# A change to a kernel

A Trainium2 kernel in Tile. Each change is traced through the code before it is run; then its result is given, and at the end why.

## The inputs

From the reference program:

~~~python
D_MODEL = 1024
BATCH = 1
SEQ = 2048
DEPTH = 1
DEC_BATCH = 1
DEC_SEQ = 32
PAST_LEN = 512
CHUNK = 64
WINDOW = 128
WINDOW_CHUNKS = WINDOW // CHUNK
ATTN_WIDTH = D_MODEL // 2
SSM_WIDTH = D_MODEL - ATTN_WIDTH
HEAD_DIM = 64
N_HEADS = ATTN_WIDTH // HEAD_DIM
N_KV_HEADS = 2
GQA_REP = N_HEADS // N_KV_HEADS
SSM_CH = 16
SSM_GROUPS = SSM_WIDTH // SSM_CH
SSM_STATE = 64
D_FF = -(-8 * D_MODEL // (3 * 256)) * 256
ROPE_THETA = 10000.0
EPS = 1e-6
Q_COLS = N_HEADS * HEAD_DIM
KV_COLS = N_KV_HEADS * HEAD_DIM
IN_COLS = Q_COLS + 2 * KV_COLS + SSM_WIDTH
kernel_name = "hybrid_streaming_s5_swa_step"
~~~

The reference program's inputs, by name, type and shape:

~~~text
x_prompt: float32 [1, 2048, 1024]
x_sample: float32 [1, 32, 1024]
cache_k: float32 [1, 1, 128, 2, 64]
cache_v: float32 [1, 1, 128, 2, 64]
state_ssm: float32 [1, 1, 32, 64, 2]
c_prompt: float32 [1, 1024]
c_sample: float32 [1, 1024]
w_ada: float32 [1, 1024, 6144]
b_ada: float32 [1, 6144]
ln1_g: float32 [1, 1024]
w_in: float32 [1, 1024, 1280]
q_norm_g: float32 [1, 64]
k_norm_g: float32 [1, 64]
attn_sinks: float32 [1, 8]
ssm_A_re: float32 [1, 32, 64]
ssm_A_im: float32 [1, 32, 64]
ssm_log_dt: float32 [1, 32]
ssm_B_re: float32 [1, 32, 64, 16]
ssm_B_im: float32 [1, 32, 64, 16]
ssm_C_re: float32 [1, 32, 16, 64]
ssm_C_im: float32 [1, 32, 16, 64]
ssm_D: float32 [1, 512]
ssm_glu_w: float32 [1, 512, 512]
ssm_glu_b: float32 [1, 512]
attn_out_g: float32 [1, 512]
ssm_out_g: float32 [1, 512]
w_out: float32 [1, 1024, 1024]
ln2_g: float32 [1, 1024]
w_gate: float32 [1, 1024, 2816]
w_up: float32 [1, 1024, 2816]
w_down: float32 [1, 2816, 1024]
~~~

## The kernel

This version passes the check below. Parts that the changes do not touch are left out, as marked.

~~~python
import math
from contextlib import ExitStack
import concourse.bass as bass
import concourse.tile as tile
from concourse import mybir
from concourse._compat import with_exitstack
F32 = mybir.dt.float32
F32R = mybir.dt.float32r
I32 = mybir.dt.int32
AF = mybir.ActivationFunctionType
ALU = mybir.AluOpType
AX = mybir.AxisListType
MULT, ADD, SUB = ALU.mult, ALU.add, ALU.subtract
D = 1024
KD = D // 128
SEQ = 2048
DEC = 32
NPT = SEQ // 128
NT = NPT + 1
NTOK = SEQ + DEC
HD = 64
NH = 8
QC = 512
KVC = 128
QKV = QC + 2 * KVC
INC = QKV + 512
FF = 2816
KF = FF // 128
EPS = 1e-6
G = 32
LC = 8
NCH = SEQ // LC
NSC = DEC // LC
# ... lines 34 to 39 stand in the diff
    ctx: ExitStack, tc: tile.TileContext,
    x_prompt, x_sample, cache_k, cache_v, state_ssm, c_prompt, c_sample,
    w_ada, b_ada, ln1_g, w_in, q_norm_g, k_norm_g, attn_sinks,
    ssm_A_re, ssm_A_im, ssm_log_dt, ssm_B_re, ssm_B_im, ssm_C_re, ssm_C_im,
    ssm_D, ssm_glu_w, ssm_glu_b, attn_out_g, ssm_out_g, w_out,
    ln2_g, w_gate, w_up, w_down, c_pack, c_rope,
    y_prompt, y_sample, k_prompt, v_prompt, ssm_prompt, k_sample, v_sample, ssm_sample,
    dbg=None, upto="F",
):
    nc = tc.nc
    V, A, P, PE, SP = nc.vector, nc.scalar, nc.gpsimd, nc.tensor, nc.sync
    dbg = dbg or {}
    def tt(e, out, a, b, op):
        e.tensor_tensor(out, a, b, op=op)
    def ts(e, out, a, s1, s2=None, op0=MULT, op1=ADD):
        if s2 is None:
            e.tensor_scalar(out, a, s1, None, op0=op0)
        else:
            e.tensor_scalar(out, a, s1, s2, op0=op0, op1=op1)
    def stt(out, a, s, b, op0, op1):
        V.scalar_tensor_tensor(out, a, s, b, op0=op0, op1=op1)
    def act(out, a, func=AF.Copy, **kw):
        A.activation(out, a, func, **kw)
    def f(a):
        return a.bitcast(F32)
    def cp(e, out, a):
        if e is A:
            act(out, a)
        else:
            e.tensor_copy(out, a)
    def split(hi, lo, src, eh, el):
        cp(eh, hi, src)
        tt(el, lo, src, f(hi), SUB)
    def mm(out, lhsT, rhs, start, stop):
        PE.matmul(out, lhsT, rhs, start=start, stop=stop)
    def mm3(out, ah, al, bh, bl, start, stop):
        mm(out, ah, bh, start, False)
        mm(out, ah, bl, False, False)
        mm(out, al, bh, False, stop)
    const = ctx.enter_context(tc.tile_pool(name="const", bufs=1))
# ... lines 80 to 87 stand in the diff
    gr_d = dram.tile([2, 5, D], F32, name="gr_d")
    kp_d = dram.tile([16, G, 256], F32, name="kp_d")
    hT_d = dram.tile([len(LATE), 2, 128, KD * 128], F32, name="hT_d")
    cpk = const.tile([128, 514], F32, name="cpk")
    ident = cpk[:, 0:128]
    jrot = cpk[:, 128:256]
# ... lines 94 to 105 stand in the diff
    sh2 = const.tile([128, 8, 2], F32, name="sh2")
    r8 = const.tile([128, G], F32, name="r8")
    zh = const.tile([128, G, 2], F32, name="zh")
    nsink = const.tile([128, 4], F32, name="nsink")
    nsinks = const.tile([128, 2], F32, name="nsinks")
    r2 = const.tile([128, NT], F32, name="r2")
    small = const.tile([16, G], F32, name="small")
    qin = ExitStack()
    pq = qin.enter_context(tc.tile_pool(name="pq", bufs=1, reuse_waits="tile"))
    pqt = qin.enter_context(tc.tile_pool(name="pqt", bufs=1, reuse_waits="tile"))
    ain = ExitStack()
    pqs = ain.enter_context(tc.tile_pool(name="pqs", bufs=2, space=bass.MemoryType.PSUM, reuse_waits="tile"))
    def qbank(nm="qp"):
        return pqs.tile([128, 512], F32, tag="q", name=nm)
    def kbank(nm="kp"):
        return pqs.tile([128, 512], F32, tag="k", name=nm, bufs=1)
    pa = ain.enter_context(tc.tile_pool(name="pa", bufs=1))
    px = ain.enter_context(tc.tile_pool(name="px", bufs=1))
    pst1 = ain.enter_context(tc.tile_pool(name="pst1", bufs=2, space=bass.MemoryType.PSUM))
    psu = ain.enter_context(tc.tile_pool(name="psu", bufs=1, space=bass.MemoryType.PSUM))
    psb = ain.enter_context(tc.tile_pool(name="psb", bufs=1, space=bass.MemoryType.PSUM))
    def bank(shape, dt=F32, nm="bg"):
        return psb.tile(shape, dt, tag="bg", name=nm)
    def abank(shape, dt=F32, nm="ad"):
        return psb.tile(shape, dt, tag="ad", name=nm)
    def tbank(shape, dt=F32, nm="tr"):
        return pst1.tile(shape, dt, tag="tr", name=nm)
    def advance(g, n=1):
        for _ in range(n):
            if next(g, None) is None:
                return
    pp = ain.enter_context(tc.tile_pool(name="pp", bufs=1, reuse_waits="tile"))
    p0 = tc.tile_pool(name="p0", bufs=1, reuse_waits="tile")
    pz = p0.__enter__()
    csl = px.tile([128, D], F32, tag="xg", name="csl", bufs=3)[0:2]
# ... lines 141 to 144 left out
    cth = px.tile([128, D], F32, tag="xg", name="cth", bufs=3)[0:2]
    act(cth, csl, AF.Tanh, scale=0.5)
# ... lines 147 to 172 left out
    def x_load(j):
        if j >= NT:
            return
        x = px.tile([128, D], F32, tag="xg", name="xg", bufs=3)
        if j < NPT:
            SP.dma_start(x, x_prompt[0, j * 128:(j + 1) * 128])
        else:
            P.memset(x, 0.0)
            SP.dma_start(x[0:DEC], x_sample[0])
        xt[j] = x
    def x_steps(p):
        tl = [j for j in (2 * p, 2 * p + 1) if j < NT]
        xs = []
        hs = [px.tile([128, 2, KD, 128], F32R, tag=t, name=t, bufs=2) for t in ("hh", "hl")]
        rs = px.tile([128, 3, 2], F32, tag="rs", name="rs", bufs=2)
# ... lines 188 to 198 left out
    def ada_vectors(i, row, getbank):
        which, half = divmod(i, 2)
        pb = getbank([128, 4, 2], nm="adv")
        for q in range(4):
            mm(pb[:, q], row[:, q * 128:(q + 1) * 128], sel, True, True)
        ks = slice(half * 4, half * 4 + 4)
        if which in (0, 3):
            V.tensor_copy((sh1 if which == 0 else sh2)[:, ks], pb)
        else:
            gv = vecs[:, 0:8] if which == 1 else vecs[:, 8:16]
            stt((sc1 if which == 1 else sc2)[:, ks], pb, 1.0,
                gv[:, ks].unsqueeze(2).to_broadcast([128, 4, 2]), ADD, MULT)
    def ada_first():
# ... lines 212 to 239 stand in the diff
    def ada_blocks(blocks, el):
        todo = [(i, k) for i in blocks for k in range(KD)]
        wfs, whl, acc = {}, {}, {}
        def load(n):
            if n < len(todo):
                i, k = todo[n]
                wf = psx.tile([128, 512], F32, tag="wf", name="adw", bufs=3)
                SP.dma_start(wf, w_ada[0, k * 128:(k + 1) * 128, i * 512:(i + 1) * 512])
                wfs[n] = wf
        def cut(n):
            if n < len(todo):
                wh = psx.tile([128, 512], F32R, tag="wh", name="adh", bufs=2)
                wl = psx.tile([128, 512], F32R, tag="wl", name="adl", bufs=2)
# ... lines 253 to 285 left out
    ek = pa.tile([128, 2, 9, 16], F32, name="ek")
# ... lines 287 to 289 left out
        def tmp(shape, tag, nm, bufs=1):
            return pp.tile(shape, F32, tag=tag, name=nm, bufs=bufs)
# ... lines 292 to 359 left out
        rr = scr()
# ... lines 361 to 403 left out
        for _ in range(3):
# ... lines 405 to 486 left out
        hr, hi = (ehi[:, i, q].unsqueeze(2).to_broadcast([128, 16, 16]) for i in range(2))
# ... lines 488 to 506 left out
        def lb(x, k0, k1, step=1):
# ... lines 508 to 514 left out
        def put(sp, o, w=128):
# ... lines 516 to 534 left out
        kb = bank([16, 4, 128], nm="kb")
# ... lines 536 to 556 left out
        pb = bank([128, 4, 128], nm="pbv")
# ... lines 558 to 563 left out
        for sp, o in ((sh, 768), (sl, 960)):
# ... lines 565 to 586 left out
    xg = x_steps(0)
    bg2 = ssm_background()
    ada_first()
    wuh = pa.tile([128, KD, 512], F32R, name="wuh")
    wul = pa.tile([128, KD, 512], F32R, name="wul")
    for k in range(KD):
        wf = wur[k // 4][:, k % 4]
# ... lines 594 to 600 stand in the diff
        for k in range(KD):
            for h in range(2):
                cs = slice(h * 384, (h + 1) * 384)
                wf = psx.tile([128, 512], F32, tag="wf", name="wqf", bufs=3)[:, 0:384]
                SP.dma_start(wf, w_in[0, k * 128:(k + 1) * 128, cs])
                split(wqh[k][:, cs], wql[k][:, cs], wf, A, V if k % 2 else P)
                yield 1
    gq = pq.tile([128, 2, 128], F32, name="gq")
    for i, gn in enumerate((q_norm_g, k_norm_g)):
# ... lines 610 to 614 left out
    psx = ain.enter_context(tc.tile_pool(name="psx", bufs=1, reuse_waits="tile"))
# ... lines 616 to 620 left out
    def qkv_steps(j, h):
# ... lines 622 to 629 left out
            rb = pqt.tile([128, 512], F32, tag="rb", name="rb")[:, 0:w]
# ... lines 631 to 644 left out
        sq = pqt.tile([128, 640], F32, tag="sq", name="sq")
        act(sq[:, 0:512], qp, AF.Square)
        act(sq[:, 512:640], kp[:, 0:128], AF.Square)
        ms = pqt.tile([128, 3, 10], F32, tag="ms", name="ms")
# ... lines 649 to 655 left out
        SP.dma_start(qkv_d[j * 128:j * 128 + n], o[0:n])
        if j == NPT - 1:
            SP.dma_start(k_prompt[0, 0].rearrange("t h d -> t (h d)"), o[:, 512:640])
            SP.dma_start(v_prompt[0, 0].rearrange("t h d -> t (h d)"), o[:, 640:768])
        if j == NPT:
            SP.dma_start(k_sample[0, 0].rearrange("t h d -> t (h d)"), o[0:n, 512:640])
            SP.dma_start(v_sample[0, 0].rearrange("t h d -> t (h d)"), o[0:n, 640:768])
# ... lines 663 to 669 stand in the diff
        cp(A, us, ub)
        SP.dma_start(u_d[j * 128:j * 128 + n], us[0:n])
    def proj_steps(j):
        h = ht.pop(j)
        if j in LATE:
            for i in range(2):
                SP.dma_start(hT_d[LATE.index(j), i], f(h[i]).rearrange("p k n -> p (k n)"))
# ... lines 677 to 689 left out
    for _ in xg:
        pass
    for p in range((NT + 1) // 2):
        xg = x_steps(p + 1) if 2 * p + 2 < NT else iter(())
# ... lines 694 to 703 left out
        for _ in xg:
            pass
    for _ in bg1:
        pass
    for _ in bg2:
# ... lines 709 to 725 left out
    class Flow:
        def __init__(self, make, n, width, lag):
            self.make, self.n, self.width, self.lag = make, n, width, lag
            self.next, self.live = 0, []
        def step(self, limit=10 ** 6):
            if (self.next < min(self.n, limit) and len(self.live) < self.width
                    and (not self.live or self.live[-1][1] >= self.lag)):
                self.live.append([self.make(self.next), 0, self.next])
                self.next += 1
            for g in list(self.live):
                g[1] += 1
                if next(g[0], None) is None:
                    self.live.remove(g)
            return bool(self.live) or self.next < self.n
        def done(self):
# ... lines 741 to 746 stand in the diff
    def mbank(shape, dt=F32, nm="mb", tag="mb", bufs=2):
        return bs1.tile(shape, dt, tag=tag, name=nm, bufs=bufs)
    gsm = pss.tile([128, NSC, G], F32, name="gsm", bufs=1)
    xf1 = pss.tile([128, 2, G], F32, name="xf1", bufs=1)
    xf2 = pss.tile([128, 2, G], F32, name="xf2", bufs=1)
    GB = 8
    bt_ = {}
    def ssm_batch(b):
# ... lines 755 to 761 stand in the diff
            cp(A, us[:, h].rearrange("c g l h -> c l g h"), ur_.rearrange("c l (g h) -> c l g h", h=16))
# ... lines 763 to 776 stand in the diff
            SP.dma_start(ec[64 * h:64 * h + 64], e_d[g])
        Th, Tl, M1h, M1l, M2h, M2l = (sm[:, 128 * i:128 * i + 128] for i in range(6))
        up = mbank([128, XC], nm="up")
        yield 1
        for b in range(2):
            PE.transpose(up[:, 128 * b:128 * b + 128], us[:, b, gi_].rearrange("c l h -> c (l h)"), ident)
# ... lines 783 to 800 left out
        xs = []
        for i, (e, xf) in enumerate(((P, xf1), (P if g % 2 else V, xf2))):
# ... lines 803 to 805 left out
            xh, xl = part(f"xh{i}"), part(f"xl{i}")
            split(xh, xl, x, A, V)
            xs.append((xh, xl))
        yield 1
        y = mbank([128, XC], nm="y", tag="y")
        mm3(y, Th, Tl, uh, ul, True, False)
# ... lines 812 to 830 stand in the diff
    def ssm_start(g):
# ... lines 832 to 838 stand in the diff
        fd.step()
# ... lines 840 to 927 stand in the diff
                         attn_sinks[0:1].rearrange("o (a b) -> o a b", b=2)[:, :, h].to_broadcast([64, 4]))
        SP.dma_start(nsinks[32 * h:32 * h + 32, :],
# ... lines 930 to 941 stand in the diff
        act(hi, kf.unsqueeze(2).to_broadcast([n, 2, 2, HD]))
        tt(V, ks[0:n, :, 1], kf.unsqueeze(2).to_broadcast([n, 2, 2, HD]), f(hi), SUB)
        kb = bbank([128, 4, 128], F32R, nm="kb")
# ... lines 945 to 966 stand in the diff
                PE.transpose(pt[:, kb, i * 128:(i + 1) * 128], pbuf[:, kv * npair + i, kb * 128:kb * 128 + 128], ident)
# ... lines 968 to 999 stand in the diff
            qb = bbank([128, 4, 128], F32R, nm="qb")
            for i in range(4):
                PE.transpose(qb[:, i, 0:n], qs[0:n, hb * 4 + i], identr[0:n, 0:n])
# ... lines 1003 to 1011 stand in the diff
            vpt = [vprev[0], vcur]
# ... lines 1013 to 1120 stand in the diff
        h2s[sb] = h2
        for pr in range(3 if sb == 3 else 2):
            xs, nt, n, s, c0 = [], 2, 128, 0, pr * 256
            if pr == 2:
                nt, n, s, c0 = 1, DEC, 1, 512
            t0 = 4 * sb + 2 * pr
            for j in range(nt):
                x = ph2.tile([128, D], F32, tag="xf", name="xf", bufs=2)
                SP.dma_start(x[0:n], x1_d[(t0 + j) * 128:(t0 + j) * 128 + n])
                xs.append(x)
            yield 1
# ... lines 1132 to 1170 stand in the diff
    pf2 = ctx.enter_context(tc.tile_pool(name="pf2", bufs=2, reuse_waits="tile"))
    fs1 = ctx.enter_context(tc.tile_pool(name="fs1", bufs=7, space=bass.MemoryType.PSUM, reuse_waits="tile"))
    def fbank(shape, dt=F32, nm="fb"):
# ... lines 1174 to 1180 stand in the diff
        wl = pf2.tile([128, D], F32R, tag="fl", name="fl", bufs=3)
        a, b = src.shape[1:]
        SP.dma_start(wf.rearrange("p (a b) -> p a b", a=a), src)
        split(wh, wl, wf, A, V)
        return wh.rearrange("p (a b) -> p a b", a=a), wl.rearrange("p (a b) -> p a b", a=a)
    def ffn_block(sb):
        last = sb == 3
        ncol = 512 + (DEC if last else 0)
        h2h, h2l = h2s.pop(sb)
        hg = h2_steps(sb + 1, fhbank) if sb < 3 else iter(())
# ... lines 1191 to 1209 left out
        cols = [(128 * i, 0, 128) for i in range(4)]
# ... lines 1211 to 1226 left out
                xr = pf2.tile([128, 512], F32, tag="xr", name="xr")
# ... lines 1228 to 1233 left out
        for _ in hg:
# ... lines 1235 to 1262 left out
def kernel(**inputs):
# ... lines 1264 to 1271 left out
    for name in _INS + ["c_pack", "c_rope"]:
        a = _np.ascontiguousarray(inputs[name] if name in inputs else consts[name])
        arrays[f"in_{name}_dram"] = a
        args.append(nc.dram_tensor(f"in_{name}_dram", a.shape, _mybir.dt.from_np(a.dtype), kind="ExternalInput").ap())
    for i, shape in enumerate(_OUTS):
        args.append(nc.dram_tensor(f"out_{i}_dram", shape, F32, kind="ExternalOutput").ap())
# ... lines 1278 to 1281 left out
~~~

## The check

Each version is built for the chip and then run in the instruction-level simulator with its race detector on. The run must end, and the outputs must be finite and agree with the reference within bounds. A version can fail by a data race, a semaphore race, a deadlock, NaN or inf, wrong values, a read of memory that it has not written, or a refusal by the build. The simulator fills memory that was never written with NaN and refuses most reads of bytes that still belong to an earlier tile. Tile gives a tile its slot at its first write; tiles of one tag take their slots in the order in which the code first writes them, while other ready work may be reordered; a deadlock over slots is found when the kernel is built.

## Change 1, to the kernel above

~~~diff
--- before.py
+++ after.py
@@ -34,6 +34,9 @@
 XC = NCH + 1 + NSC + 1
 SM = 1152
 MAGIC = 12582912.0
+CB = 3
+NATT = 6
+ASTART = 0
 LATE = [0, 1, 2, 3, 4, 5]
 @with_exitstack
 def hybrid_kernel(
@@ -80,8 +83,8 @@
     dram = ctx.enter_context(tc.tile_pool(name="dram", bufs=1, space=bass.MemoryType.DRAM))
     qkv_d = dram.tile([NTOK, QKV], F32, name="qkv_d")
     u_d = dram.tile([NTOK, 512], F32, name="u_d")
-    g_d = dram.tile([NTOK, 512], F32, name="g_d")
-    att_d = dram.tile([NTOK, 512], F32, name="att_d")
+    gt_d = dram.tile([512, LC, NCH], F32, name="gt_d")
+    gs_d = dram.tile([DEC, 512], F32, name="gs_d")
     x1_d = dram.tile([NTOK, D], F32, name="x1_d")
     sm_d = dram.tile([G, 128, SM], F32, name="sm_d")
     e_d = dram.tile([G, HD, 2, XC], F32, name="e_d")
@@ -94,12 +97,16 @@
     sel = cpk[0:5, 256:258]
     selb = [cpk[0:5, 258 + 128 * s:386 + 128 * s] for s in range(2)]
     identr = const.tile([128, 128], F32R, name="identr")
-    mhalf = const.tile([128, 1], F32, name="mhalf")
+    cols = const.tile([128, 8], F32, name="cols")
+    mhalf, ones, epsv = cols[:, 0:1], cols[:, 2:4], cols[:, 4:6]
     V.memset(mhalf, -0.5)
+    V.memset(ones, 1.0)
+    V.memset(epsv[:, 0:1], EPS)
+    V.memset(epsv[:, 1:2], 4.0 * EPS)
     def rpow(out, ss, n, eps, scr):
         ts(P, scr, ss, 1.0 / n, eps)
         tt(P, out, scr, mhalf[0:scr.shape[0]].to_broadcast(list(scr.shape)), ALU.pow)
-    vecs = const.tile([128, 24], F32, name="vecs")
+    vecs = const.tile([128, 28], F32, name="vecs")
     sc1 = const.tile([128, 8, 2], F32, name="sc1")
     sh1 = const.tile([128, 8, 2], F32, name="sh1")
     sc2 = const.tile([128, 8, 2], F32, name="sc2")
@@ -212,28 +219,33 @@
         acc = [qbank(), qbank(), kbank()]
         acc.append(psu.tile([128, 512], F32, tag="ub", name="adf"))
         rows = [pz.tile([5, 512], F32, name=f"adr{i}") for i in range(4)]
-        for i in range(4):
-            SP.dma_start(rows[i][4:5], b_ada[0:1, i * 512:(i + 1) * 512])
         for k in range(KD):
+            if k == 3:
+                for i in range(4):
+                    SP.dma_start(rows[i][4:5], b_ada[0:1, i * 512:(i + 1) * 512])
+            if k == 7:
+                x_load(0)
+                x_load(1)
+                advance(xg)
             for i in (2, 3, 0, 1):
                 wf = wq_tile("wqh" if k % 2 else "wql", 2 * (k // 2 % 2) * 2 + i, F32)[:, 0:512]
                 wh = pz.tile([128, 512], F32R, tag="adfh", name="adfh", bufs=2)
                 wl = pz.tile([128, 512], F32R, tag="adfl", name="adfl", bufs=2)
                 SP.dma_start(wf, w_ada[0, k * 128:(k + 1) * 128, i * 512:(i + 1) * 512])
-                split(wh, wl, wf, A, P if i == 1 else V)
+                split(wh, wl, wf, A, V)
                 mm(acc[i], cst[:, k], wh, k == 0, False)
                 mm(acc[i], cst[:, k], wl, False, k == KD - 1)
-        x_load(0)
-        x_load(1)
-        vrow = pz.tile([24, 128], F32, name="vrow")
+        vrow = pz.tile([28, 128], F32, name="vrow")
         SP.dma_start(vrow[0:8], ln1_g[0].rearrange("(k p) -> k p", p=128))
         SP.dma_start(vrow[8:16], ln2_g[0].rearrange("(k p) -> k p", p=128))
         SP.dma_start(vrow[16:20], attn_out_g[0].rearrange("(k p) -> k p", p=128))
         SP.dma_start(vrow[20:24], ssm_out_g[0].rearrange("(k p) -> k p", p=128))
-        pv = tbank([128, 24])
-        PE.transpose(pv, vrow, ident[0:24, 0:24])
+        SP.dma_start(vrow[24:28], ssm_glu_b[0].rearrange("(k p) -> k p", p=128))
+        pv = tbank([128, 28])
+        PE.transpose(pv, vrow, ident[0:28, 0:28])
         V.tensor_copy(vecs, pv)
-        advance(xg, 2)
+        ts(V, vecs[:, 24:28], vecs[:, 24:28], 0.5)
+        advance(xg)
         for i in (2, 3, 0, 1):
             V.tensor_copy(rows[i][0:4], acc[i][0:4])
             ada_vectors(i, rows[i], tbank)
@@ -594,7 +606,7 @@
         SP.dma_start(wf, w_in[0, k * 128:(k + 1) * 128, QKV:INC])
         split(wuh[:, k], wul[:, k], wf, A, V if k % 2 else P)
         advance(xg)
-        advance(bg2)
+    advance(bg2, 8)
     wqh, wql = ([wq_tile(t, k) for k in range(KD)] for t in ("wqh", "wql"))
     x_load(2)
     def wq_steps():
@@ -663,7 +675,7 @@
         yield 1
     def u_steps(j, h):
         n = 128 if j < NPT else DEC
-        ub = psu.tile([128, 512], F32, tag="ub", name="ub")
+        ub = qbank() if j in LATE else psu.tile([128, 512], F32, tag="ub", name="ub")
         yield from product(ub, h, [wuh[:, k] for k in range(KD)], [wul[:, k] for k in range(KD)], 0, 512)
         yield 1
         us = psx.tile([128, 512], F32, tag="us", name="us")
@@ -741,6 +753,8 @@
             return min([g[2] for g in self.live], default=self.next)
     pqs = qin.enter_context(tc.tile_pool(name="pqs", bufs=1, space=bass.MemoryType.PSUM, reuse_waits="tile"))
     pdh = qin.enter_context(tc.tile_pool(name="pdh", bufs=2, reuse_waits="tile"))
+    ptop = ExitStack()
+    pat = ptop.enter_context(tc.tile_pool(name="pat", bufs=1, reuse_waits="tile", side="right"))
     sin = ExitStack()
     pss = sin.enter_context(tc.tile_pool(name="pss", bufs=4, reuse_waits="tile", side="right"))
     bs1 = sin.enter_context(tc.tile_pool(name="bs1", bufs=1, space=bass.MemoryType.PSUM, reuse_waits="tile", side="right"))
@@ -755,7 +769,6 @@
         c0 = slice(128 * b, 128 * b + 128)
         us = pss.tile([128, 2, GB, LC, 16], F32, tag="us", name="us", bufs=2)
         uss = pss.tile([6, GB, LC, 16], F32, tag="uss", name="uss", bufs=2)
-        go = pss.tile([128, 2, LC, 128], F32, tag="go", name="go", bufs=2)
         for h in range(2):
             ur_ = pss.tile([128, LC, 128], F32, tag="ur", name="ur", bufs=2)
             SP.dma_start(ur_, u_d[h * 1024:(h + 1) * 1024, c0].rearrange("(c l) d -> c l d", l=LC))
@@ -763,14 +776,14 @@
         usr = pss.tile([128, LC, 128], F32, tag="ur", name="usr", bufs=2)[0:6]
         V.memset(usr, 0.0)
         SP.dma_start(usr[1:5], u_d[SEQ:NTOK, c0].rearrange("(c l) d -> c l d", l=LC))
-        P.tensor_copy(uss.rearrange("c g l h -> c l g h"), usr.rearrange("c l (g h) -> c l g h", h=16))
-        bt_[b] = (us, uss, go)
+        cp(A, uss.rearrange("c g l h -> c l g h"), usr.rearrange("c l (g h) -> c l g h", h=16))
+        bt_[b] = (us, uss)
     def part(t, dt=F32R):
         return pss.tile([128, XC], dt, tag=t, name=t)
     def ssm_group(g):
         b_, gi_ = divmod(g, GB)
-        us, uss, go = bt_[b_]
-        sm = pss.tile([128, SM], F32R, tag="sm", name="sm", bufs=3)
+        us, uss = bt_[b_]
+        sm = pss.tile([128, SM], F32R, tag="sm", name="sm", bufs=4)
         SP.dma_start(f(sm), sm_d[g])
         ec = pss.tile([128, 2, XC], F32, tag="ec", name="ec")
         for h in range(2):
@@ -812,19 +825,9 @@
         mm3(y, M1h, M1l, *xs[0], False, False)
         mm3(y, M2h, M2l, *xs[1], False, True)
         g2 = t
-        act(g2, y, AF.Square, scale=math.sqrt(0.044715))
-        stt(g2, g2, 1.0, y, ADD, MULT)
-        act(g2, g2, AF.Tanh, scale=math.sqrt(2.0 / math.pi))
-        stt(g2, g2, 1.0, y, ADD, MULT)
-        yield 1
-        gp = mbank([128, 2, 128], nm="gp")
-        for b in range(2):
-            PE.transpose(gp[:, b], g2[:, 128 * b:128 * b + 128], ident)
-        cp(A, go[:, :, :, 16 * gi_:16 * gi_ + 16], gp.rearrange("p b (l h) -> p b l h", l=LC))
-        if gi_ == GB - 1:
-            for h in range(2):
-                SP.dma_start(g_d[h * 1024:(h + 1) * 1024, 128 * b_:128 * b_ + 128].rearrange("(c l) d -> c l d", l=LC),
-                             go[:, h])
+        act(g2, y, AF.Gelu_apprx_tanh)
+        yield 1
+        SP.dma_start(gt_d[16 * g:16 * g + 16].rearrange("h l c -> l h c"), g2[:, 0:256])
         P.tensor_copy(gsm[:, :, g], g2[:, 257:261])
         yield 1
     ssm_batch(0)
@@ -832,7 +835,7 @@
         if g % GB == 2 and g // GB < 3:
             ssm_batch(g // GB + 1)
         return ssm_group(g)
-    fm = Flow(ssm_start, G, 5, 1)
+    fm = Flow(ssm_start, G, 6, 1)
     fd = Flow(deferred, len(LATE), 1, 0)
     fm.step()
     while fm.step() and fd.step():
@@ -840,88 +843,16 @@
     while fd.step():
         pass
     qin.close()
-    cw = ExitStack()
-    pcw = cw.enter_context(tc.tile_pool(name="pcw", bufs=1, reuse_waits="tile"))
-    pct = tc.tile_pool(name="pct", bufs=2, reuse_waits="tile")
-    pcs = pct.__enter__()
-    woh = [pcw.tile([128, D], F32R, name=f"woh{k}") for k in range(KD)]
-    wol = [pcw.tile([128, D], F32R, name=f"wol{k}") for k in range(KD)]
-    glh = pcw.tile([128, 4, 512], F32R, name="glh")
-    gll = pcw.tile([128, 4, 512], F32R, name="gll")
-    glb = pcw.tile([128, 512], F32, name="glb")
-    SP.dma_start(glb, ssm_glu_b[0:1, :].to_broadcast([128, 512]))
-    def gate_rows(which, pool, tmp, getbank):
-        gb = pool.tile([128, 2, D], F32, name=f"gb{which}")
-        grow = tmp.tile([5, D], F32, name=f"grow{which}", bufs=1)
-        SP.dma_start(grow, gr_d[which])
-        for s in range(2):
-            for h in range(2):
-                b = getbank([128, 512])
-                mm(b, selb[s], grow[:, h * 512:(h + 1) * 512], True, True)
-                cp(A, gb[:, s, h * 512:(h + 1) * 512], b)
-        return gb
-    g1b = gate_rows(0, pcw, pcs, mbank)
-    def c_weights():
-        yield 1
-        for k in range(4):
-            wf = pcs.tile([128, 512], F32, tag="cwf", name="cwf")
-            SP.dma_start(wf, ssm_glu_w[0, k * 128:(k + 1) * 128])
-            split(glh[:, k], gll[:, k], wf, A, V)
-            yield 1
-        for k in range(KD):
-            for h in range(2):
-                hs_ = slice(h * 512, (h + 1) * 512)
-                wf = pcs.tile([128, 512], F32, tag="cwf", name="cwf")
-                SP.dma_start(wf, w_out[0, k * 128:(k + 1) * 128, hs_])
-                act(woh[k][:, hs_], wf, scale=vecs[:, 16 + k:17 + k])
-                stt(wol[k][:, hs_], wf, vecs[:, 16 + k:17 + k], f(woh[k][:, hs_]), MULT, SUB)
-            yield 1
-    cg = c_weights()
-    n = 0
-    while fm.step():
-        n += 1
-        if n % 3:
-            advance(cg)
-    for _ in cg:
-        pass
-    gsp = mbank([128, 128], nm="gsp")
-    PE.transpose(gsp, gsm.rearrange("p c g -> p (c g)"), ident)
-    gss = pcs.tile([128, 128], F32, name="gss", bufs=1)
-    V.tensor_copy(gss, gsp)
-    for c in range(NSC):
-        SP.dma_start(g_d[SEQ + LC * c:SEQ + LC * c + LC].rearrange("l (g h) -> g l h", h=16),
-                     gss[32 * c:32 * c + 32].rearrange("g (l h) -> g l h", l=LC))
-    fp = mbank([128, 64], nm="fp")
-    mm(fp, ident, xf1.rearrange("p s g -> p (s g)"), True, False)
-    mm(fp, jrot, xf2.rearrange("p s g -> p (s g)"), False, True)
-    fsb = pcs.tile([128, 64], F32, name="fsb", bufs=1)
-    V.tensor_copy(fsb, fp)
-    fp2 = mbank([64, 128], nm="fp2")
-    PE.transpose(fp2, fsb, ident)
-    fin = pcs.tile([64, HD, 2], F32, name="fin", bufs=1)
-    V.tensor_copy(fin.rearrange("g p t -> g t p"), fp2.rearrange("g (t p) -> g t p", t=2))
-    SP.dma_start(ssm_prompt[0, 0], fin[0:32])
-    SP.dma_start(ssm_sample[0, 0], fin[32:64])
-    pct.__exit__(None, None, None)
-    sin.close()
-    if upto == "B":
-        cw.close()
-        return
-    cin = ExitStack()
-    pc1 = cin.enter_context(tc.tile_pool(name="pc1", bufs=1, reuse_waits="tile"))
-    pc2 = cin.enter_context(tc.tile_pool(name="pc2", bufs=2, reuse_waits="tile"))
-    cs1 = cin.enter_context(tc.tile_pool(name="cs1", bufs=2, space=bass.MemoryType.PSUM, reuse_waits="tile"))
-    def cbank(shape, dt=F32, nm="cb"):
-        return cs1.tile(shape, dt, tag="cb", name=nm, bufs=4)
-    bbank = cbank
-    def obank(shape, dt=F32, nm="co"):
-        return cs1.tile(shape, dt, tag="co", name=nm, bufs=1)
     bin_ = ExitStack()
-    pb_ = bin_.enter_context(tc.tile_pool(name="pb", bufs=1, reuse_waits="tile", side="right"))
-    pb2 = bin_.enter_context(tc.tile_pool(name="pb2", bufs=2, reuse_waits="tile", side="right"))
-    as2 = bin_.enter_context(tc.tile_pool(name="as2", bufs=1, space=bass.MemoryType.PSUM, reuse_waits="tile", side="right"))
-    def vbank():
-        return as2.tile([128, 2, 256], F32, tag="ops", name="ops")
+    pb_ = bin_.enter_context(tc.tile_pool(name="pb", bufs=1, reuse_waits="tile"))
+    pb2 = bin_.enter_context(tc.tile_pool(name="pb2", bufs=2, reuse_waits="tile"))
+    as2 = bin_.enter_context(tc.tile_pool(name="as2", bufs=2, space=bass.MemoryType.PSUM, reuse_waits="tile"))
+    turn, CBANK = [0], []
+    def bbank(shape, dt=F32, nm="ab"):
+        turn[0] += 1
+        if CBANK and turn[0] % 3:
+            return CBANK[0](shape, dt, nm)
+        return as2.tile(shape, dt, tag="ab", name=nm)
     for h in range(4):
         if h < 2:
             SP.dma_start(nsink[64 * h:64 * h + 64, :],
@@ -930,12 +861,9 @@
                      attn_sinks[0:1].rearrange("o (a b) -> o a b", b=4)[:, :, h].to_broadcast([32, 2]))
     ts(V, nsink, nsink, -1.0)
     ts(V, nsinks, nsinks, -1.0)
-    kts = pb_.tile([128, 4, 160], F32R, name="kts")
     pe_ = [pb_.tile([128, 4, 256], F32, name=f"pbuf{o}") for o in range(2)]
-    psm = pb_.tile([128, 2, 256], F32, name="psm")
     P.memset(pe_[0][:, :, 192:256], 0.0)
     P.memset(pe_[1][:, :, 0:64], 0.0)
-    P.memset(psm[:, :, 160:256], 0.0)
     def kv_split(kf, vf, dst, n):
         ks = pb2.tile([128, 2, 2, 2, HD], F32R, tag="ks", name="ks", bufs=1)
         hi = ks[0:n, :, 0]
@@ -945,22 +873,28 @@
         for i in range(4):
             PE.transpose(kb[:, i, 0:n], ks[0:n, i // 2, i % 2].rearrange("t a d -> t (a d)"), identr[0:n, 0:n])
         cp(A, dst, f(kb[:, :, 0:n]))
-        vs = pb2.tile([128, 2, 128], F32R, tag="vs", name="vs", bufs=4)
-        split(vs[0:n, :, 0:64], vs[0:n, :, 64:128], vf, A, P)
+        vs = pb2.tile([128, 2, 2, 2, HD], F32R, tag="vs", name="vs", bufs=4)
+        hi = vs[0:n, :, 0]
+        act(hi, vf.unsqueeze(2).to_broadcast([n, 2, 2, HD]))
+        tt(P, vs[0:n, :, 1], vf.unsqueeze(2).to_broadcast([n, 2, 2, HD]), f(hi), SUB)
         return vs
-    def softmax(sp, pbuf, lo, hi, m, ns):
-        st_ = pb2.tile([128, 5, 4], F32, tag="st", name="st")
-        nm, sm_, ek = st_[:, 0, 0:m], st_[:, 1, 0:m], st_[:, 2, 0:m]
-        V.tensor_reduce(nm, sp[:, 0:m, lo:hi], AX.X, ALU.max, negate=True)
+    def softmax(sp, pbuf, lo, hi, ns):
+        m = sum(x.shape[1] for x in sp)
+        mk = m // len(sp)
+        st_ = pb2.tile([128, 3, 4], F32, tag="st", name="st")
+        nm, sm_, ek = (st_[:, i, 0:m] for i in range(3))
+        for kv, x in enumerate(sp):
+            V.tensor_reduce(nm[:, kv * mk:kv * mk + mk], x[:, :, lo:hi], AX.X, ALU.max, negate=True)
         tt(V, nm, nm, ns, ALU.min)
         for i in range(m):
-            act(pbuf[:, i, lo:hi], sp[:, i, lo:hi], AF.Exp, bias=nm[:, i:i + 1], accum_out=sm_[:, i:i + 1])
+            act(pbuf[:, i, lo:hi], sp[i // mk][:, i % mk, lo:hi], AF.Exp, bias=nm[:, i:i + 1], accum_out=sm_[:, i:i + 1])
         tt(V, ek, nm, ns, SUB)
         act(ek, ek, AF.Exp)
         tt(V, sm_, sm_, ek, ADD)
         V.reciprocal(sm_, sm_)
         tt(P, pbuf[:, 0:m, lo:hi], pbuf[:, 0:m, lo:hi], sm_.unsqueeze(2).to_broadcast([128, m, hi - lo]), MULT)
-    def pv_part(pbuf, vlist, kbs, npair, ncol, ob, kv):
+    def p_split(pbuf, kbs, npair, kv):
+        nc_ = npair * 128
         pt = bbank([128, 2, 256], nm="pt")
         for i in range(npair):
             for kb in kbs:
@@ -968,32 +902,35 @@
         th = pb2.tile([128, 2, 256], F32R, tag="th", name="th")
         tl = pb2.tile([128, 2, 256], F32R, tag="tl", name="tl")
         k0, k1 = kbs[0], kbs[-1] + 1
-        split(th[:, k0:k1, 0:ncol], tl[:, k0:k1, 0:ncol], pt[:, k0:k1, 0:ncol], A, V)
-        n = 2 * len(kbs)
-        c = 0
-        for kb in kbs:
-            kn = vlist[kb][1]
-            for x in (th, tl):
-                mm(ob[:, kv, 0:ncol], vlist[kb][0][0:kn, kv], x[0:kn, kb, 0:ncol], c == 0, c == n - 1)
-                c += 1
-    def att_out(osb, n, row0):
-        at = pb2.tile([128, NH, HD], F32, tag="at", name="at")
-        for hb in range(2):
-            tb_ = bbank([128, 4, 128], nm="ob")
-            for i in range(4):
-                PE.transpose(tb_[0:n, i], osb[:, hb * 4 + i, 0:n], ident)
-            V.tensor_reduce(at[0:n, hb * 4:hb * 4 + 4], tb_[0:n].rearrange("t h (a d) -> t h d a", a=2), AX.X, ADD)
-        SP.dma_start(att_d[row0:row0 + n], at[0:n].rearrange("t h d -> t (h d)"))
+        split(th[:, k0:k1, 0:nc_], tl[:, k0:k1, 0:nc_], pt[:, k0:k1, 0:nc_], A, V)
+        return th, tl
+    def p_values(parts, vlist, kbs, npair, out):
+        w = npair * 128
+        ob = bbank([128, 2 * w], nm="ob")
+        n = 3 * len(kbs)
+        for kv in range(2):
+            th, tl = parts[kv]
+            c = 0
+            for kb in kbs:
+                vs, kn = vlist[kb]
+                vh, vl = (vs[0:kn, kv, i].rearrange("t a d -> t (a d)") for i in range(2))
+                for a, b in ((vh, th), (vl, th), (vh, tl)):
+                    mm(ob[:, kv * w:kv * w + w], a, b[0:kn, kb, 0:w], c == 0, c == n - 1)
+                    c += 1
+        obv = ob.rearrange("p (m x q) -> p m x q", m=4, x=2)
+        for x in range(2):
+            cp(V if x else A, out[64 * x:64 * x + 64], obv[64 * x:64 * x + 64, :, x])
     vprev = [None, None]
+    atts = {}
     def attention_tile(j):
         n = 128 if j < NPT else DEC
-        qkv = pb2.tile([128, QKV], F32, tag="qkv", name="qkv")
+        qkv = pb2.tile([128, QKV], F32, tag="qkv", name="qkv", bufs=1)
         SP.dma_start(qkv[0:n], qkv_d[j * 128:j * 128 + n])
         yield 1
         qs = pb2.tile([128, NH, 128], F32R, tag="qs", name="qs", bufs=1)
         qv = qkv[0:n, 0:512].rearrange("p (h d) -> p h d", d=HD)
         split(qs[0:n, :, 0:64], qs[0:n, :, 64:128], qv, A, P)
-        qt = pb2.tile([128, NH * 128], F32R, tag="qt", name="qt")
+        qt = pb2.tile([128, NH * 128], F32R, tag="qt", name="qt", bufs=1)
         qw = n // 2 if j < NPT else n
         qtv = qt[:, 0:NH * n].rearrange("p (o h q) -> p h o q", h=NH, q=qw)
         for hb in range(2):
@@ -1003,9 +940,10 @@
             cp(V if hb else A, qtv[:, hb * 4:hb * 4 + 4], f(qb[:, :, 0:n]).rearrange("p h (o q) -> p h o q", q=qw))
         kf = qkv[0:n, 512:640].rearrange("p (h d) -> p h d", d=HD)
         vf = qkv[0:n, 640:768].rearrange("p (h d) -> p h d", d=HD)
-        osb = pb2.tile([128, NH, 128], F32, tag="osb", name="osb")
+        kt = pb2.tile([128, 4, 256], F32R, tag="kt", name="kt")
+        att = pat.tile([128, 4, 128], F32, tag="att", name="att", bufs=NATT)
+        atts[j] = att
         if j < NPT:
-            kt = pb2.tile([128, 4, 256], F32R, tag="kt", name="kt")
             vcur = kv_split(kf, vf, kt[:, :, 128:256], n)
             if j:
                 V.tensor_copy(kt[:, :, 0:128], f(vprev[1][:, :, 128:256]))
@@ -1013,108 +951,217 @@
             vprev[0], vprev[1] = vcur, kt
             yield 1
             vlist = [(vpt[0], 128), (vcur, 128)]
+            kbs = (0, 1) if j else (1,)
             for o in range(2):
                 lo, hi = (64 * o, 192 + 64 * o) if j else (128, 192 + 64 * o)
-                sp = as2.tile([128, 4, 256], F32, tag="s", name="s")
+                sp = [bbank([128, 2, 256], nm="s") for _ in range(2)]
                 for pr in range(4):
                     for x in range(2):
-                        mm(sp[:, pr, lo:hi], qt[:, 512 * o + 128 * pr:512 * o + 128 * pr + 128],
+                        mm(sp[pr // 2][:, pr % 2, lo:hi], qt[:, 512 * o + 128 * pr:512 * o + 128 * pr + 128],
                            kt[:, (pr // 2) * 2 + x, lo:hi], x == 0, x == 1)
-                softmax(sp, pe_[o], lo, hi, 4, nsink)
+                softmax(sp, pe_[o], lo, hi, nsink)
                 yield 1
             for o in range(2):
-                ob = vbank()
+                parts = []
                 for kv in range(2):
-                    pv_part(pe_[o], vlist, (0, 1) if j else (1,), 2, 256, ob, kv)
+                    parts.append(p_split(pe_[o], kbs, 2, kv))
                     yield 1
-                cp(A, osb[:, :, 64 * o:64 * o + 64], ob.rearrange("p k (h q) -> p (k h) q", q=64))
+                p_values(parts, vlist, kbs, 2, att[:, :, 64 * o:64 * o + 64])
         else:
             ckv = pb2.tile([128, 2, 128], F32, tag="ckv", name="ckv", bufs=1)
             SP.dma_start(ckv[:, 0], cache_k[0, 0].rearrange("t h d -> t (h d)"))
             SP.dma_start(ckv[:, 1], cache_v[0, 0].rearrange("t h d -> t (h d)"))
             vc = kv_split(ckv[:, 0].rearrange("p (h d) -> p h d", d=HD), ckv[:, 1].rearrange("p (h d) -> p h d", d=HD),
-                          kts[:, :, 0:128], 128)
-            vo = kv_split(kf, vf, kts[:, :, 128:160], n)
-            sp = as2.tile([128, 4, 256], F32, tag="s", name="s")
+                          kt[:, :, 0:128], 128)
+            vo = kv_split(kf, vf, kt[:, :, 128:160], n)
+            sp = bbank([128, 2, 256], nm="s")
             for kv in range(2):
                 for x in range(2):
-                    mm(sp[:, kv, 0:160], qt[:, 128 * kv:128 * kv + 128], kts[:, kv * 2 + x], x == 0, x == 1)
-            softmax(sp, psm, 0, 160, 2, nsinks)
-            yield 1
-            ob = vbank()
-            for kv in range(2):
-                pv_part(psm, [(vc, 128), (vo, DEC)], (0, 1), 1, 128, ob, kv)
-            yield 1
-            cp(V, osb[:, :, 0:DEC], ob[:, :, 0:128].rearrange("p k (h q) -> p k h q", q=DEC))
-        att_out(osb, n, j * 128)
-        yield 1
-    mparts = {}
-    def c_prep(j):
-        n = 128 if j < NPT else DEC
-        r0 = j * 128
-        gn = pc2.tile([128, 512], F32, tag="gn", name="gn")
-        mg = pc2.tile([128, D], F32, tag="mg", name="mg")
-        if n < 128:
-            V.memset(gn, 0.0)
-            V.memset(mg, 0.0)
-        SP.dma_start(gn[0:n], g_d[r0:r0 + n])
-        SP.dma_start(mg[0:n, 0:512], att_d[r0:r0 + n])
-        yield 1
-        gb = cbank([128, 4, 128])
+                    mm(sp[:, kv, 0:160], qt[:, 128 * kv:128 * kv + 128], kt[:, kv * 2 + x, 0:160], x == 0, x == 1)
+            P.memset(pe_[0][:, 0:2, 160:192], 0.0)
+            softmax([sp], pe_[0], 0, 160, nsinks)
+            yield 1
+            parts = [p_split(pe_[0], (0, 1), 1, kv) for kv in range(2)]
+            yield 1
+            p_values(parts, [(vc, 128), (vo, DEC)], (0, 1), 1, att[:, :, 0:DEC])
+        yield 1
+    fa = Flow(attention_tile, NT, 2, 5)
+    n = 0
+    while fm.step():
+        n += 1
+        if n > ASTART:
+            fa.step(NATT)
+    gsp = mbank([128, 128], nm="gsp")
+    PE.transpose(gsp, gsm.rearrange("p c g -> p (c g)"), ident)
+    gss = pss.tile([128, 128], F32, name="gss", bufs=1)
+    V.tensor_copy(gss, gsp)
+    for c in range(NSC):
+        SP.dma_start(gs_d[LC * c:LC * c + LC].rearrange("l (g h) -> g l h", h=16),
+                     gss[32 * c:32 * c + 32].rearrange("g (l h) -> g l h", l=LC))
+    fp = mbank([128, 64], nm="fp")
+    mm(fp, ident, xf1.rearrange("p s g -> p (s g)"), True, False)
+    mm(fp, jrot, xf2.rearrange("p s g -> p (s g)"), False, True)
+    fsb = pss.tile([128, 64], F32, name="fsb", bufs=1)
+    V.tensor_copy(fsb, fp)
+    fp2 = mbank([64, 128], nm="fp2")
+    PE.transpose(fp2, fsb, ident)
+    fin = pss.tile([64, HD, 2], F32, name="fin", bufs=1)
+    V.tensor_copy(fin.rearrange("g p t -> g t p"), fp2.rearrange("g (t p) -> g t p", t=2))
+    SP.dma_start(ssm_prompt[0, 0], fin[0:32])
+    SP.dma_start(ssm_sample[0, 0], fin[32:64])
+    sin.close()
+    if upto == "B":
+        bin_.close()
+        ptop.close()
+        return
+    cin = ExitStack()
+    pcw = cin.enter_context(tc.tile_pool(name="pcw", bufs=1, reuse_waits="tile", side="right"))
+    pc2 = cin.enter_context(tc.tile_pool(name="pc2", bufs=2, reuse_waits="tile", side="right"))
+    cs1 = cin.enter_context(tc.tile_pool(name="cs1", bufs=1, space=bass.MemoryType.PSUM, reuse_waits="tile", side="right"))
+    def cbank(shape, dt=F32, nm="cb"):
+        return cs1.tile(shape, dt, tag="cb", name=nm, bufs=CB)
+    def obank(shape, dt=F32, nm="co"):
+        return cs1.tile(shape, dt, tag="co", name=nm, bufs=6 - CB)
+    CBANK.append(cbank)
+    glh = pcw.tile([128, 4, 512], F32R, name="glh")
+    gll = pcw.tile([128, 4, 512], F32R, name="gll")
+    woh = [pcw.tile([128, D], F32R, name=f"woh{k}") for k in range(KD)]
+    wol = [pcw.tile([128, D], F32R, name=f"wol{k}") for k in range(KD)]
+    def stage(nm):
+        return pc2.tile([128, 512], F32, tag="tc", name=nm)
+    def gate_rows(which, samples, pool, tmp, getbank):
+        gb = pool.tile([128, len(samples), D], F32, tag=f"gb{which}", name=f"gb{which}", bufs=1)
+        for h in range(2):
+            grow = tmp(f"grow{which}")[0:5]
+            SP.dma_start(grow, gr_d[which, :, h * 512:(h + 1) * 512])
+            for i, s in enumerate(samples):
+                b = getbank([128, 512])
+                mm(b, selb[s], grow, True, True)
+                cp(A, gb[:, i, h * 512:(h + 1) * 512], b)
+        return gb
+    def c_weights():
         for k in range(4):
-            PE.transpose(gb[:, k], gn[:, k * 128:(k + 1) * 128], ident)
-        gh = pc2.tile([128, 4, 128], F32R, tag="gh", name="gh", bufs=1)
-        gl = pc2.tile([128, 4, 128], F32R, tag="gl", name="gl", bufs=1)
-        act(gh, gb, scale=0.5)
-        stt(gl, gb, 0.5, f(gh), MULT, SUB)
-        yield 1
-        z = cbank([128, 512])
-        for k in range(4):
-            mm3(z, gh[:, k], gl[:, k], glh[:, k], gll[:, k], k == 0, k == 3)
-        zs = pc2.tile([128, 512], F32, tag="zs", name="zs", bufs=1)
-        tt(V, zs, z, glb, ADD)
-        act(zs, zs, AF.Tanh, scale=0.5)
-        rs = pc2.tile([128, 6], F32, tag="rsc", name="rsc")
-        jk = pc2.tile([128, 512], F32, tag="jkd", name="jkc", bufs=1)
+            wf = stage("cwf")
+            SP.dma_start(wf, ssm_glu_w[0, k * 128:(k + 1) * 128])
+            split(glh[:, k], gll[:, k], wf, A, V)
+            yield 1
+        for k in range(KD):
+            for h in range(2):
+                hs_ = slice(h * 512, (h + 1) * 512)
+                wf = stage("cwf")
+                SP.dma_start(wf, w_out[0, k * 128:(k + 1) * 128, hs_])
+                act(woh[k][:, hs_], wf, scale=vecs[:, 16 + k:17 + k])
+                stt(wol[k][:, hs_], wf, vecs[:, 16 + k:17 + k], f(woh[k][:, hs_]), MULT, SUB)
+            yield 1
+    g1b = [None]
+    graw, ssm = {}, {}
+    def g_load(b):
+        g = pc2.tile([128, 4, LC, 64], F32, tag="gr", name="gr", bufs=1)
+        if b < 4:
+            for k in range(4):
+                SP.dma_start(g[:, k], gt_d[128 * k:128 * k + 128, :, 64 * b:64 * b + 64])
+        else:
+            gn = stage("gn")[0:DEC]
+            SP.dma_start(gn, gs_d)
+            gb = cbank([128, 4, DEC])
+            for k in range(4):
+                PE.transpose(gb[:, k], gn[:, k * 128:(k + 1) * 128], ident[0:DEC, 0:DEC])
+            V.tensor_copy(g[:, :, :, 0:NSC], gb.rearrange("p k (c l) -> p k l c", l=LC))
+        graw[b] = g
+    def c_prep(u):
+        b, h = divmod(u, 2)
+        if u == 0:
+            g_load(0)
+        n = 256 if u < 8 else DEC
+        nch = n // LC
+        g = graw[b][:, :, :, nch * h:nch * h + nch].rearrange("p k l c -> p k c l")
+        yield 1
+        def cl(x):
+            return x.rearrange("p k (c l) -> p k c l", l=LC)
+        gh = pc2.tile([128, 4, 256], F32R, tag="gh", name="gh", bufs=1)
+        gl = pc2.tile([128, 4, 256], F32R, tag="gl", name="gl", bufs=1)
         for i in range(2):
-            if i:
-                stt(mg[:, 512:1024], zs, 1.0, gn, ADD, MULT)
-            act(jk, mg[:, 512 * i:512 * i + 512], AF.Square, accum_out=rs[:, i:i + 1])
-            rpow(rs[:, 2 + i:3 + i], rs[:, i:i + 1], 512, EPS * (16.0 if i else 1.0), rs[:, 4 + i:5 + i])
-            act(mg[:, 512 * i:512 * i + 512], mg[:, 512 * i:512 * i + 512], scale=rs[:, 2 + i:3 + i])
-        yield 1
-        mh = pc2.tile([128, KD, 128], F32R, tag="mh", name="mh")
-        ml = pc2.tile([128, KD, 128], F32R, tag="ml", name="ml")
-        mparts[j] = (mh, ml)
+            ks = slice(2 * i, 2 * i + 2)
+            split(cl(gh[:, ks, 0:n]), cl(gl[:, ks, 0:n]), g[:, ks], A, V)
+        yield 1
+        mh = pc2.tile([128, 4, 256], F32R, tag="mh", name="mh")
+        ml = pc2.tile([128, 4, 256], F32R, tag="ml", name="ml")
+        sq = pc2.tile([128, 4, 256], F32, tag="sq", name="sq", bufs=1)
         for i in range(2):
-            tb_ = cbank([128, 4, 128])
-            for k in range(4):
-                PE.transpose(tb_[:, k], mg[:, (4 * i + k) * 128:(4 * i + k + 1) * 128], ident)
-            split(mh[:, 4 * i:4 * i + 4], ml[:, 4 * i:4 * i + 4], tb_, A, V)
-            yield 1
+            ms = slice(2 * i, 2 * i + 2)
+            zb = cbank([128, 2, 256])
+            z = pc2.tile([128, 2, 256], F32, tag="z", name="z")
+            for m in range(2):
+                o = 256 * i + 128 * m
+                for k in range(4):
+                    mm3(zb[:, m, 0:n], glh[:, k, o:o + 128], gll[:, k, o:o + 128], gh[:, k, 0:n], gl[:, k, 0:n],
+                        k == 0, k == 3)
+                yield 1
+                act(z[:, m, 0:n], zb[:, m, 0:n], AF.Tanh, scale=0.5, bias=vecs[:, 24 + 2 * i + m:25 + 2 * i + m])
+                zv = z[:, m, 0:n].rearrange("p (c l) -> p c l", l=LC)
+                stt(zv, zv, 1.0, g[:, 2 * i + m], ADD, MULT)
+            tt(P, sq[:, ms, 0:n], z[:, :, 0:n], z[:, :, 0:n], MULT)
+            split(mh[:, ms, 0:n], ml[:, ms, 0:n], z[:, :, 0:n], A, V)
+        ss = pc2.tile([128, 256], F32, tag="ss", name="ss")
+        V.tensor_reduce(ss[:, 0:n], sq[:, :, 0:n].rearrange("p k n -> p n k"), AX.X, ADD)
+        ssm[u] = (mh, ml, ss)
+        if h or u == 8:
+            if b < 4:
+                g_load(b + 1)
+        yield 1
     def c_out(j):
         n = 128 if j < NPT else DEC
         s = 0 if j < NPT else 1
         r0 = j * 128
-        mh, ml = mparts.pop(j)
-        x = pc2.tile([128, D], F32, tag="xc", name="xc")
-        SP.dma_start(x[0:n], x_prompt[0, r0:r0 + n] if s == 0 else x_sample[0])
-        rs = pc2.tile([128, 3], F32, tag="rso", name="rso")
+        c0 = 128 * (j % 2)
+        if j in (0, NPT):
+            g1b[0] = gate_rows(0, [s], pcw, stage, cbank)
+        mh, ml, ss = ssm[j // 2]
+        att = atts.pop(j)[:, :, 0:n]
+        xs = []
         for h in range(2):
-            o = obank([128, 512])
+            x = pc2.tile([128, 512], F32, tag="xc", name="xc")[0:n]
+            SP.dma_start(x, (x_prompt[0, r0:r0 + n] if s == 0 else x_sample[0])[:, h * 512:(h + 1) * 512])
+            xs.append(x)
+        ah = pc2.tile([128, 4, 128], F32R, tag="ah", name="ah")
+        al = pc2.tile([128, 4, 128], F32R, tag="al", name="al")
+        split(ah[:, :, 0:n], al[:, :, 0:n], att, A, V)
+        sq = pc2.tile([128, 4, 256], F32, tag="sq", name="sqa", bufs=1)[:, :, 0:n]
+        tt(P, sq, att, att, MULT)
+        sa = pc2.tile([128, 128], F32, tag="sa", name="sa")
+        V.tensor_reduce(sa[:, 0:n], sq.rearrange("p k n -> p n k"), AX.X, ADD)
+        yield 1
+        rs = pc2.tile([128, 8], F32, tag="rso", name="rso")
+        rr = rs[:, 0:2]
+        for h in range(2):
             hs_ = slice(h * 512, (h + 1) * 512)
-            for k in range(KD):
-                mm3(o, mh[:, k], ml[:, k], woh[k][:, hs_], wol[k][:, hs_], k == 0, k == KD - 1)
+            oa = obank([128, 512])
+            os_ = obank([128, 512])
+            for k in range(4):
+                mm3(oa[0:n], ah[:, k, 0:n], al[:, k, 0:n], woh[k][:, hs_], wol[k][:, hs_], k == 0, k == 3)
                 if k % 2:
                     yield 1
-            t = pc2.tile([128, 512], F32, tag="tc", name="tc", bufs=1)
-            tt(V, t[0:n], o[0:n], g1b[0:n, s, hs_], MULT)
-            tt(P, x[0:n, hs_], x[0:n, hs_], t[0:n], ADD)
-            jk = pc2.tile([128, 512], F32, tag="jkd", name="jkd", bufs=1)
-            act(jk[0:n], x[0:n, hs_], AF.Square, accum_out=rs[0:n, h:h + 1])
-        SP.dma_start(x1_d[r0:r0 + n], x[0:n])
-        tt(V, rs[0:n, 0:1], rs[0:n, 0:1], rs[0:n, 1:2], ADD)
-        rpow(r2[0:n, j:j + 1], rs[0:n, 0:1], D, EPS, rs[0:n, 2:3])
+            if h == 0:
+                rb = cbank([128, 2, 2], nm="rb")
+                mm(rb[0:n, 0], sa[:, 0:n], ones, True, True)
+                mm(rb[0:n, 1], ss[:, c0:c0 + n], ones, True, True)
+                stt(rs[0:n, 2:4], rb[0:n, :, 0], 1.0 / 512, epsv[0:n], MULT, ADD)
+                tt(P, rr[0:n], rs[0:n, 2:4], mhalf[0:n].to_broadcast([n, 2]), ALU.pow)
+            for k in range(4):
+                mm3(os_[0:n], mh[:, k, c0:c0 + n], ml[:, k, c0:c0 + n], woh[4 + k][:, hs_], wol[4 + k][:, hs_],
+                    k == 0, k == 3)
+                if k % 2:
+                    yield 1
+            t = stage("t")
+            act(t[0:n], oa[0:n], scale=rr[0:n, 0:1])
+            stt(t[0:n], os_[0:n], rr[0:n, 1:2], t[0:n], MULT, ADD)
+            tt(P, t[0:n], t[0:n], g1b[0][0:n, 0, hs_], MULT)
+            x = xs[h]
+            tt(P, x, x, t[0:n], ADD)
+            act(t[0:n], x, AF.Square, accum_out=rs[0:n, 4 + h:5 + h])
+            SP.dma_start(x1_d[r0:r0 + n, hs_], x)
+        tt(V, rs[0:n, 6:7], rs[0:n, 4:5], rs[0:n, 5:6], ADD)
+        rpow(r2[0:n, j:j + 1], rs[0:n, 6:7], D, EPS, rs[0:n, 7:8])
         yield 1
     def h2_steps(sb, getbank):
         h2 = [ph2.tile([128, KD, 544], F32R, tag=t, name=t) for t in ("h2h", "h2l")]
@@ -1132,39 +1179,36 @@
             hs = [h[:, :, c0:c0 + n * nt].rearrange("p k (j n) -> p j k n", j=nt) for h in h2]
             yield from norm_steps(xs, r2[:, t0:t0 + nt], s, hs, n, sc2, sh2, getbank, ph2)
     h2s = {}
-    fa = Flow(attention_tile, NT, 2, 5)
-    fp = Flow(c_prep, NT, 1, 0)
+    cg = c_weights()
+    fp = Flow(c_prep, 9, 1, 0)
     fc = Flow(c_out, NT, 1, 0)
-    while fa.step():
-        fp.step(fa.done())
-        for _ in range(2):
-            fc.step(fp.done() - 1)
+    def out_step():
+        return fc.step(min(fa.done(), 2 * fp.done()))
+    while fa.step(fc.done() + NATT):
+        advance(cg)
+        fp.step(fc.done() // 2 + 2)
+        for _ in range(3):
+            out_step()
+    for _ in cg:
+        pass
     bin_.close()
-    ph2 = ctx.enter_context(tc.tile_pool(name="ph2", bufs=1, reuse_waits="tile", side="right"))
-    hin = ExitStack()
-    hs1 = hin.enter_context(tc.tile_pool(name="hs1", bufs=2, space=bass.MemoryType.PSUM, reuse_waits="tile", side="right"))
-    def hbank(shape, dt=F32, nm="ch"):
-        return hs1.tile(shape, dt, tag="ch", name=nm)
-    hg = h2_steps(0, hbank)
+    ph2 = ctx.enter_context(tc.tile_pool(name="ph2", bufs=1, reuse_waits="tile"))
+    hg = h2_steps(0, cbank)
     while True:
-        more = fp.step()
+        fp.step(fc.done() // 2 + 2)
+        more = False
         for _ in range(3):
-            more = fc.step(fp.done() - 1 if more else NT) or more
+            more = out_step() or more
         if fc.done() > 3:
             advance(hg)
         if not more:
             break
     for _ in hg:
         pass
-    if "att" in dbg:
-        SP.dma_start(dbg["att"], att_d)
-        SP.dma_start(dbg["g"], g_d)
-        SP.dma_start(dbg["qkv"], qkv_d)
     if "x1" in dbg:
         SP.dma_start(dbg["x1"], x1_d)
-    hin.close()
     cin.close()
-    cw.close()
+    ptop.close()
     if upto == "C":
         return
     pf1 = ctx.enter_context(tc.tile_pool(name="pf1", bufs=1, reuse_waits="tile"))
@@ -1174,7 +1218,7 @@
         return fs1.tile(shape, dt, tag="fb", name=nm)
     def fhbank(shape, dt=F32, nm="fhb"):
         return fs1.tile(shape, dt, tag="fhb", name=nm, bufs=1)
-    g2b = gate_rows(1, pf1, pf1, fbank)
+    g2b = gate_rows(1, [0, 1], pf1, lambda nm: pf2.tile([128, 512], F32, tag="xr", name=nm), fbank)
     def weight(src):
         wf = pf2.tile([128, D], F32, tag="ff", name="ff", bufs=3)
         wh = pf2.tile([128, D], F32R, tag="fh", name="fh", bufs=4)
~~~

### Trace

1. The diff in order.
 - Constants CB, NATT and ASTART. DRAM tiles gt_d and gs_d replace g_d and att_d.
 - `cols` holds mhalf, ones and epsv; vecs grows to 28 columns.
 - `ada_first`: bias DMAs move to k==3, x_load and an xg step to k==7; vrow has 28 rows.
 - `advance(bg2, 8)` moves out of the weight loop; LATE tiles take `qbank()` for ub.
 - New right-side pool pat (tag att, 6 slots). SSM: `go` dropped, sm bufs 4, one Gelu activation, a DMA to gt_d, Flow width 6.
 - Attention now runs beside the SSM groups, with PSUM tag ab (2) plus cbank; the output goes to att tiles in SBUF.
 - Phase C: pools pcw, pc2, cs1 (cb 3, co 3); `c_weights`, `g_load`, `c_prep`, `c_out` are rewritten, as are the driving loops; ph2 moves left; gate_rows takes samples.

2. Constants and vecs. `V.memset(ones, 1.0)` and both epsv memsets precede use. vrow rows 24:28 come from ssm_glu_b, the transpose uses `ident[0:28, 0:28]`, and the last four columns are halved. `AF.Tanh, scale=0.5, bias=vecs[:, 24...]` gives tanh((z+b)/2). Closed.

3. Is the GELU scaling consistent? The old path carried 2·gelu, with scale 0.5 and 16·EPS. The new path carries gelu, and `stt(zv, zv, 1.0, g...)` gives 2·g·sigmoid, so 4·EPS in epsv[:,1] is right. The mean of squares comes from `ones` matmuls over partitions, with factor 1/512. Closed.

4. gt_d indexing. g2 partitions are (l h), columns 0:256 are chunks; the destination is `"h l c -> l h c"`. Loads take `64 * b:64 * b + 64`, b=0..3, and c_prep takes 32 chunks (256 tokens). Unit 8 has nch=4 from the gs_d transposes. The element order agrees.

5. Attention. ob is [128, 512], one bank; kv 0 ends its chain before kv 1 starts, so the second start's clearing of bits loses nothing (the Trainium skill's PSUM page: only bits are cleared, not data). `obv` splits 4×2×64, head 2m+x landing on partitions 64x. In the sample, w=128 gives 4×2×32. pe_[0] columns 160:192 are zeroed by the memset and 192:256 from the start. Tile 16 rewrites pe_[0] at its step 2, when tile 15 is at step 7 and has read pe_[0] in steps 5 and 6. Closed.

6. att slots: `fa.step(fc.done() + NATT)` starts at most tile fc.done()+5, six live. mh and ml: c_prep(u) needs u < fc.done()//2+2, so c_out(2u-3) is finished before u takes its slot. Tag sq has one slot shared by c_prep (held over two yields) and sqa. The rest of c_prep needs no cb tile after that hold begins, so it can run ahead of the stalled sqa.

7. PSUM in phase C: ab 2 + cb 3 + co 3 = 8 banks. SBUF in bytes: pat 12288, pcw 16384+65536+4096 = 86016, pc2 about 60480, pb and pb2 about 47232, const about 3680; total about 209696. The Trainium skill's SBUF page gives about 208 KiB usable, 212992. It fits by about 3 KiB on the printed tiles. Temporaries of norm_steps in ph2 are left out of the listing.

8. Who writes glh and gll before c_prep reads them? The writer is the generator `c_weights`, which writes one k and then hits `yield 1`. The old leading `yield 1` is gone, but so is the old draining: formerly `for _ in cg: pass` stood before any c_prep. Now the only calls before or among the readers are `advance(cg)`, one per trip of `while fa.step(fc.done() + NATT)`; the drain follows that loop.

9. Running that loop by hand. Flow.step starts a generator and steps it in the same call; fp's limit is 0//2+2 = 2, so c_prep(0) starts on trip 1.
 - Trip 1: cg writes glh[:, 0]; c_prep(0) runs g_load(0) to its first yield.
 - Trip 2: cg writes glh[:, 1]; c_prep(0) splits gh and gl, second yield.
 - Trip 3: cg writes glh[:, 2]; c_prep(0) enters i=0, m=0 and issues `mm3(zb[:, m, 0:n], glh[:, k, o:o + 128], gll[:, k, o:o + 128], ...)` for k = 0, 1, 2, 3 before its next yield.
 - Trip 4: cg writes glh[:, 3] and gll[:, 3].
 The k=3 matmuls of trip 3 therefore precede, in code order, the only write of their operand.

10. Could fa.step end the loop early, or cg have a head start? After phase B at most 6 of 17 tiles have started, so fa.step returns true through `self.next < self.n`. cg is created just before the loop. No head start exists. Tile derives dependencies from code order, so the write of glh[:, 3] becomes a write-after-read behind those matmuls; nothing makes the read wait for it.

11. woh in the same way. c_prep(0) has seven yields and ends on trip 8, so fp.done() becomes 1 there and c_out(0) takes three steps: split, woh[0..1], woh[2..3]. cg has then written woh[0..3]. On trip 9 cg writes woh[4], and the next c_out step reads woh[4] and woh[5]; woh[5] is written on trip 10. This is a second read ahead of its write, here of a whole tile that has not had a first write. How the builder treats such a tile is unknown; it might stop there.

12. Remaining places. gate_rows at j==16 takes the single gb0 slot after all readers of the first one. Pools close last-in first-out on each side: sin, then cin, then ptop on the right; bin_ then ph2 on the left. No fault here.

13. Weighing. The reads of glh[:, 3] and woh[5] ahead of their writes follow from fixed Python loops, so they hold on every schedule. They touch bytes that no instruction of this tile has written: NaN fill or an earlier pool's data. The forecast is a refused read of unwritten or foreign memory. Lesser chances are a build stop over woh[5] and NaN reported first.

Verdict before the run: it reads memory that it has not written, or goes out of bounds (chance of passing: 4 in 100).

### Result

The version read memory that it had not written, or went out of bounds.

~~~text
RuntimeError: Attempt to read data for sbuf tensor glh_6645 (id: 1168) accessed memory that's potentially conflicting with
  - us_5375 (line 770, id: 962)
~~~

## Trying a fix

Steps 8 to 11 found it. The refused read is of `glh_6645` (id 1168), from step 9's early matmul; its unwritten bytes still belong to the SSM tile `us_5375` (line 770, id 962). A four-block head start for `cg` also mends `gll` and step 11's `woh` and `wol`.

~~~diff
--- before.py
+++ after.py
@@ -1181,4 +1181,5 @@
     h2s = {}
     cg = c_weights()
+    advance(cg, 4)
     fp = Flow(c_prep, 9, 1, 0)
     fc = Flow(c_out, NT, 1, 0)
~~~

The four advances write all of `glh` and `gll` before `c_prep(0)` exists. Trips 1 to 8 then write `woh[0]` to `woh[7]`; `c_out(0)` starts on trip 8, after that trip's `advance(cg)`. No tile is added, so space is unchanged, and the two `tc` staging slots are reused at once. The margin is exact but fixed by the loops. The main risk is a later fault in phase C or wrong values that the early stop hid. Chance of passing: 78 in 100.

The patched version passed the check.

The pass confirms the head start. The patched version was not run on a chip. The patch cures the fault: the reads that came too early now follow their writes in code order, so Tile makes them wait for those writes, and no part of the change is given up.

"The margin is exact" is false. Trip 8 finishes `woh[7]`, but `woh[6]` and `woh[7]` are first read on trip 9, so `advance(cg, 3)` would do by count. The passing run does not test that.

## Why change 1 failed

The rule is that a read must follow its write in code order, because Tile takes dependencies from that order and adds no wait for a write that the code issues later. In the first kernel `for _ in cg: pass` stood before any `c_prep` and protected both the `glh` and the `woh` reads.

That the refused slice is k = 3 is likely, since the message prints no slice. On a chip the k = 3 product would use leftover `us` bytes, so by the code's order the values would be wrong (not run).

The trace in hindsight. The forecast was right. Steps 8 and 9 decided it, and their trip counts recount correctly.

Step 6 is false where it says "The rest of c_prep needs no cb tile after that hold begins". `sq` is first written by `tt(P, sq[:, ms, 0:n], ...)` at the end of i = 0, and i = 1 then takes another `zb = cbank([128, 2, 256])`. The pass of the patched version shows no deadlock there.

Step 11's second fault, `woh[5]` read on trip 9 and written on trip 10, is correct by count. The patched version lacks it, because its head start moves that write to trip 6. The guess that the builder "might stop there" is settled: the failing version was built, and the simulator refused a read of `glh`. Step 7 left the `norm_steps` temporaries uncounted; the patched version carries the same pools and passed.

To carry over. When weights are loaded by a generator interleaved with their consumers, and a full drain before the consumers is removed, count by trip which slices are written before the first consumer step that reads each of them.
